# Rounding of the loaded mixer rows for the output projection during the neighbourhood-attention softmax: work split between engines and its semaphores

A Trainium2 kernel in raw Bass, reviewed for correctness before it was run.

## The reference

~~~python
import jax, jax.numpy as jnp
from jax import lax
import numpy as np
D_MODEL = 2048
BATCH = 1
SEQ = 512
DEPTH = 1
GRID_W = 64
CTX_LEN = 256
MLA_HEADS = 6
MLA_NOPE = 128
MLA_ROPE = 64
MLA_V = 128
MLA_Q_LORA = 512
MLA_KV_LORA = 256
ML_HEADS = 4
ML_DH = 192
ML_CHUNK = 64
ML_CONV = 3
NA_HEADS = 4
NA_DH = 128
NA_KR = 8
NA_KC = 16
D_FF = 256 * ((8 * D_MODEL // 3 + 255) // 256)
FFN_CONV = 3
ROPE_BASE = 10000.0
EPS = 1e-6
Q_BLOCK = 128
N_MOD = 6
MLA_W = MLA_HEADS * MLA_V
ML_W = ML_HEADS * ML_DH
NA_W = NA_HEADS * NA_DH
D_MIX = MLA_W + ML_W + NA_W
IN_SIZES = (MLA_Q_LORA, MLA_KV_LORA, MLA_ROPE, ML_W, ML_W, ML_W, ML_W, 2 * ML_HEADS, 2 * ML_HEADS, NA_W, NA_W, NA_W)
D_IN = sum(IN_SIZES)
IN_OFFSETS = tuple(sum(IN_SIZES[:i + 1]) for i in range(len(IN_SIZES) - 1))
kernel_name = 'hybrid_mla_mlstm_natten_convffn_dit'
def rmsnorm(x, g):
    xf = x.astype(jnp.float32)
    y = xf * lax.rsqrt(jnp.mean(xf * xf, axis=-1, keepdims=True) + EPS)
    return (y * g.astype(jnp.float32)).astype(x.dtype)
def dwconv(x, w, b):
    k = w.shape[0]
    pad = k // 2
    y = lax.conv_general_dilated(x, w[:, None, :].astype(x.dtype), (1,), [(pad, pad)],
                                 dimension_numbers=('NWC', 'WIO', 'NWC'), feature_group_count=x.shape[-1])
    return y + b
def axial_rope(n_tokens, dim):
    t = jnp.arange(n_tokens)
    row = (t // GRID_W).astype(jnp.float32)
    col = (t % GRID_W).astype(jnp.float32)
    n_freq = dim // 4
    inv = ROPE_BASE ** (-jnp.arange(n_freq, dtype=jnp.float32) / n_freq)
    ang = jnp.concatenate([row[:, None] * inv, col[:, None] * inv], axis=-1)
    return jnp.cos(ang), jnp.sin(ang)
def apply_rope(x, cos, sin):
    xp = x.astype(jnp.float32).reshape(x.shape[:-1] + (x.shape[-1] // 2, 2))
    x1, x2 = xp[..., 0], xp[..., 1]
    y = jnp.stack([x1 * cos - x2 * sin, x1 * sin + x2 * cos], axis=-1)
    return y.reshape(x.shape).astype(x.dtype)
def ada_mod(cond, w, b):
    return jnp.split(jax.nn.silu(cond) @ w + b, N_MOD, axis=-1)
def block_attention(q, k, v, scale):
    B, S, H, dq = q.shape
    dv = v.shape[-1]
    nb = S // Q_BLOCK
    qb = jnp.moveaxis(q.reshape(B, nb, Q_BLOCK, H, dq), 1, 0)
    def attend(qi):
        s = jnp.einsum('bqhd,bkhd->bhqk', qi, k).astype(jnp.float32) * scale
        p = jax.nn.softmax(s, axis=-1).astype(v.dtype)
        return jnp.einsum('bhqk,bkhd->bqhd', p, v)
    o = lax.map(attend, qb)
    return jnp.moveaxis(o, 0, 1).reshape(B, S, H * dv)
def mla_qkv(q_lat_in, kv_lat_in, k_rope_in, q_norm, kv_norm, w_uq, w_uk, w_uv, rope):
    B, S, _ = q_lat_in.shape
    q = (rmsnorm(q_lat_in, q_norm) @ w_uq).reshape(B, S, MLA_HEADS, MLA_NOPE + MLA_ROPE)
    c_kv = rmsnorm(kv_lat_in, kv_norm)
    k_nope = (c_kv @ w_uk).reshape(B, S, MLA_HEADS, MLA_NOPE)
    v = (c_kv @ w_uv).reshape(B, S, MLA_HEADS, MLA_V)
    q_nope, q_rope = q[..., :MLA_NOPE], q[..., MLA_NOPE:]
    k_rope = k_rope_in
    if rope is not None:
        cos, sin = rope
        q_rope = apply_rope(q_rope, cos[:, None, :], sin[:, None, :])
        k_rope = apply_rope(k_rope, cos, sin)
    k_rope = jnp.broadcast_to(k_rope[:, :, None, :], (B, S, MLA_HEADS, MLA_ROPE))
    return (jnp.concatenate([q_nope, q_rope], axis=-1), jnp.concatenate([k_nope, k_rope], axis=-1), v)
def mlstm_prepare(q_in, k_in, v_in, o_in, i_in, f_in, conv_w, conv_b, i_bias, f_bias):
    B, S, _ = q_in.shape
    qk = jax.nn.silu(dwconv(jnp.concatenate([q_in, k_in], axis=-1), conv_w, conv_b))
    def heads(a):
        return a.reshape(B, S, ML_HEADS, ML_DH).transpose(0, 2, 1, 3).astype(jnp.float32)
    def gates(a, bias):
        return (a.reshape(B, S, 2, ML_HEADS) + bias).astype(jnp.float32).transpose(2, 0, 3, 1)
    q = heads(qk[..., :ML_W])
    k = heads(qk[..., ML_W:]) * (ML_DH ** -0.5)
    v = heads(v_in)
    log_i = gates(i_in, i_bias)
    log_f = jax.nn.log_sigmoid(gates(f_in, f_bias))
    o = jax.nn.sigmoid(o_in)
    return q, k, v, log_i, log_f, o
def mlstm_scan(q, k, v, log_i, log_f, state):
    B, H, S, d = q.shape
    L = ML_CHUNK
    nc = S // L
    def chunks(a):
        return jnp.moveaxis(a.reshape((B, H, nc, L) + a.shape[3:]), 2, 0)
    lower = jnp.tril(jnp.ones((L, L), dtype=bool))
    def step(carry, inp):
        C, n, m = carry
        qc, kc, vc, li, lf = inp
        b = jnp.cumsum(lf, axis=-1)
        dmat = jnp.where(lower, b[..., :, None] - b[..., None, :] + li[..., None, :], -jnp.inf)
        g = b + m[..., None]
        m_t = jnp.maximum(g, dmat.max(axis=-1))
        w_loc = jnp.exp(dmat - m_t[..., None])
        w_st = jnp.exp(g - m_t)
        a = jnp.einsum('bhtd,bhsd->bhts', qc, kc) * w_loc
        num = w_st[..., None] * jnp.einsum('bhvd,bhtd->bhtv', C, qc) + jnp.einsum('bhts,bhsv->bhtv', a, vc)
        den = w_st * jnp.einsum('bhd,bhtd->bht', n, qc) + a.sum(axis=-1)
        h = num / jnp.maximum(jnp.abs(den), jnp.exp(-m_t))[..., None]
        b_end = b[..., -1]
        e_log = b_end[..., None] - b + li
        m_new = jnp.maximum(b_end + m, e_log.max(axis=-1))
        decay = jnp.exp(b_end + m - m_new)
        e = jnp.exp(e_log - m_new[..., None])
        C_new = decay[..., None, None] * C + jnp.einsum('bhs,bhsv,bhsd->bhvd', e, vc, kc)
        n_new = decay[..., None] * n + jnp.einsum('bhs,bhsd->bhd', e, kc)
        return (C_new, n_new, m_new), h
    state, h = lax.scan(step, state, (chunks(q), chunks(k), chunks(v), chunks(log_i), chunks(log_f)))
    return state, jnp.moveaxis(h, 0, 2).reshape(B, H, S, d)
def mlstm_bidirectional(ctx_in, lat_in):
    qc, kc, vc, lic, lfc, oc = ctx_in
    ql, kl, vl, lil, lfl, ol = lat_in
    B, H, _, d = ql.shape
    h_ctx = jnp.zeros_like(qc)
    h_lat = jnp.zeros_like(ql)
    for direction in range(2):
        if direction == 1:
            flip = lambda a: jnp.flip(a, axis=2)
        else:
            flip = lambda a: a
        init = (jnp.zeros((B, H, d, d), jnp.float32), jnp.zeros((B, H, d), jnp.float32), jnp.zeros((B, H), jnp.float32))
        st_ctx, hc = mlstm_scan(flip(qc), flip(kc), flip(vc), flip(lic[direction]), flip(lfc[direction]), init)
        _, hl = mlstm_scan(flip(ql), flip(kl), flip(vl), flip(lil[direction]), flip(lfl[direction]), st_ctx)
        h_ctx = h_ctx + flip(hc)
        h_lat = h_lat + flip(hl)
    def merge(h, o):
        return (h.transpose(0, 2, 1, 3).reshape(o.shape) * o).astype(o.dtype)
    return merge(h_ctx, oc), merge(h_lat, ol)
def neighbourhood_attention(q, k, v, k_ctx, v_ctx, rpb):
    B, S, H, d = q.shape
    rows = S // GRID_W
    kr = min(NA_KR, rows)
    kc = NA_KC
    scale = d ** -0.5
    qg = q.reshape(B, rows, GRID_W, H, d)
    kg = k.reshape(B, rows, GRID_W, H, d)
    vg = v.reshape(B, rows, GRID_W, H, d)
    cols = jnp.arange(GRID_W)
    col_idx = jnp.clip(cols - kc // 2, 0, GRID_W - kc)[:, None] + jnp.arange(kc)[None, :]
    dc = col_idx - cols[:, None] + (NA_KC - 1)
    n_loc = kr * kc
    def one_row(r):
        r0 = jnp.clip(r - kr // 2, 0, rows - kr)
        kn = lax.dynamic_slice_in_dim(kg, r0, kr, axis=1)[:, :, col_idx]
        vn = lax.dynamic_slice_in_dim(vg, r0, kr, axis=1)[:, :, col_idx]
        qr = lax.dynamic_index_in_dim(qg, r, axis=1, keepdims=False)
        dr = r0 + jnp.arange(kr) - r + (NA_KR - 1)
        bias = rpb[:, dr[None, :, None], dc[:, None, :]].astype(jnp.float32)
        s_loc = jnp.einsum('bqhd,brqchd->bhqrc', qr, kn).astype(jnp.float32) * scale + bias
        s_ctx = jnp.einsum('bqhd,bkhd->bhqk', qr, k_ctx).astype(jnp.float32) * scale
        s = jnp.concatenate([s_loc.reshape(B, H, GRID_W, n_loc), s_ctx], axis=-1)
        p = jax.nn.softmax(s, axis=-1).astype(v.dtype)
        p_loc = p[..., :n_loc].reshape(B, H, GRID_W, kr, kc)
        return (jnp.einsum('bhqrc,brqchd->bqhd', p_loc, vn)
                + jnp.einsum('bhqk,bkhd->bqhd', p[..., n_loc:], v_ctx))
    o = lax.map(one_row, jnp.arange(rows))
    return jnp.moveaxis(o, 0, 1).reshape(B, S, H * d)
def token_mixers(hn_ctx, hn_lat, w_in, mla_q_norm, mla_kv_norm, mla_w_uq, mla_w_uk, mla_w_uv,
                 ml_conv_w, ml_conv_b, ml_i_bias, ml_f_bias, na_rpb, w_out, rope, need_ctx_out):
    pc = jnp.split(hn_ctx @ w_in, IN_OFFSETS, axis=-1)
    pl = jnp.split(hn_lat @ w_in, IN_OFFSETS, axis=-1)
    mq_c, mk_c, mv_c = mla_qkv(pc[0], pc[1], pc[2], mla_q_norm, mla_kv_norm, mla_w_uq, mla_w_uk, mla_w_uv, None)
    mq_l, mk_l, mv_l = mla_qkv(pl[0], pl[1], pl[2], mla_q_norm, mla_kv_norm, mla_w_uq, mla_w_uk, mla_w_uv, rope)
    mla_scale = (MLA_NOPE + MLA_ROPE) ** -0.5
    mla_lat = block_attention(mq_l, jnp.concatenate([mk_c, mk_l], axis=1), jnp.concatenate([mv_c, mv_l], axis=1), mla_scale)
    ml_ctx, ml_lat = mlstm_bidirectional(
        mlstm_prepare(pc[3], pc[4], pc[5], pc[6], pc[7], pc[8], ml_conv_w, ml_conv_b, ml_i_bias, ml_f_bias),
        mlstm_prepare(pl[3], pl[4], pl[5], pl[6], pl[7], pl[8], ml_conv_w, ml_conv_b, ml_i_bias, ml_f_bias))
    def na_heads(a):
        return a.reshape(a.shape[0], a.shape[1], NA_HEADS, NA_DH)
    nq_c, nk_c, nv_c = na_heads(pc[9]), na_heads(pc[10]), na_heads(pc[11])
    na_lat = neighbourhood_attention(na_heads(pl[9]), na_heads(pl[10]), na_heads(pl[11]), nk_c, nv_c, na_rpb)
    out_lat = jnp.concatenate([mla_lat, ml_lat, na_lat], axis=-1) @ w_out
    if not need_ctx_out:
        return None, out_lat
    mla_ctx = block_attention(mq_c, mk_c, mv_c, mla_scale)
    na_ctx = block_attention(nq_c, nk_c, nv_c, NA_DH ** -0.5)
    out_ctx = jnp.concatenate([mla_ctx, ml_ctx, na_ctx], axis=-1) @ w_out
    return out_ctx, out_lat
def conv_ffn(hn, w_up, conv_w, conv_b, w_down):
    u = dwconv(hn @ w_up, conv_w, conv_b)
    gate, val = jnp.split(u, 2, axis=-1)
    return (jax.nn.silu(gate) * val) @ w_down
def setup_inputs(seed: int = 0) -> dict:
    key = jax.random.key(seed)
    ks = jax.random.split(key, 25)
    f32 = jnp.float32
    L = DEPTH
    def nrm(i, shape, scale):
        return jax.random.normal(ks[i], shape, f32) * scale
    return {
        'x': nrm(0, (BATCH, SEQ, D_MODEL), 1.0),
        'c': nrm(1, (BATCH, D_MODEL), 1.0),
        'ctx': nrm(2, (BATCH, CTX_LEN, D_MODEL), 1.0),
        'c_ctx': nrm(3, (D_MODEL,), 1.0),
        'ada_w': nrm(4, (L, D_MODEL, N_MOD * D_MODEL), 0.5 * D_MODEL ** -0.5),
        'ada_b': nrm(5, (L, N_MOD * D_MODEL), 0.02),
        'norm1_g': 1.0 + nrm(6, (L, D_MODEL), 0.02),
        'norm2_g': 1.0 + nrm(7, (L, D_MODEL), 0.02),
        'w_in': nrm(8, (L, D_MODEL, D_IN), D_MODEL ** -0.5),
        'mla_q_norm': 1.0 + nrm(9, (L, MLA_Q_LORA), 0.02),
        'mla_kv_norm': 1.0 + nrm(10, (L, MLA_KV_LORA), 0.02),
        'mla_w_uq': nrm(11, (L, MLA_Q_LORA, MLA_HEADS * (MLA_NOPE + MLA_ROPE)), MLA_Q_LORA ** -0.5),
        'mla_w_uk': nrm(12, (L, MLA_KV_LORA, MLA_HEADS * MLA_NOPE), MLA_KV_LORA ** -0.5),
        'mla_w_uv': nrm(13, (L, MLA_KV_LORA, MLA_HEADS * MLA_V), MLA_KV_LORA ** -0.5),
        'ml_conv_w': nrm(14, (L, ML_CONV, 2 * ML_W), ML_CONV ** -0.5),
        'ml_conv_b': nrm(15, (L, 2 * ML_W), 0.02),
        'ml_i_bias': nrm(16, (L, 2, ML_HEADS), 0.1),
        'ml_f_bias': jnp.linspace(3.0, 6.0, ML_HEADS, dtype=f32) + nrm(17, (L, 2, ML_HEADS), 0.1),
        'na_rpb': nrm(18, (L, NA_HEADS, 2 * NA_KR - 1, 2 * NA_KC - 1), 0.1),
        'w_out': nrm(19, (L, D_MIX, D_MODEL), D_MIX ** -0.5),
        'ffn_w_up': nrm(20, (L, D_MODEL, 2 * D_FF), D_MODEL ** -0.5),
        'ffn_conv_w': nrm(21, (L, FFN_CONV, 2 * D_FF), FFN_CONV ** -0.5),
        'ffn_conv_b': nrm(22, (L, 2 * D_FF), 0.02),
        'ffn_w_down': nrm(23, (L, D_FF, D_MODEL), D_FF ** -0.5),
        'final_norm_g': 1.0 + nrm(24, (D_MODEL,), 0.02),
    }
def reference(x, c, ctx, c_ctx, ada_w, ada_b, norm1_g, norm2_g, w_in, mla_q_norm, mla_kv_norm,
              mla_w_uq, mla_w_uk, mla_w_uv, ml_conv_w, ml_conv_b, ml_i_bias, ml_f_bias, na_rpb, w_out,
              ffn_w_up, ffn_conv_w, ffn_conv_b, ffn_w_down, final_norm_g):
    rope = axial_rope(x.shape[1], MLA_ROPE)
    h = x
    hc = ctx
    for l in range(DEPTH):
        last = l == DEPTH - 1
        sh1, sc1, g1, sh2, sc2, g2 = ada_mod(c[:, None, :], ada_w[l], ada_b[l])
        sh1c, sc1c, g1c, sh2c, sc2c, g2c = ada_mod(c_ctx[None, :], ada_w[l], ada_b[l])
        hn_lat = rmsnorm(h, norm1_g[l]) * (1.0 + sc1) + sh1
        hn_ctx = rmsnorm(hc, norm1_g[l]) * (1.0 + sc1c) + sh1c
        mix_ctx, mix_lat = token_mixers(hn_ctx, hn_lat, w_in[l], mla_q_norm[l], mla_kv_norm[l], mla_w_uq[l],
                                        mla_w_uk[l], mla_w_uv[l], ml_conv_w[l], ml_conv_b[l], ml_i_bias[l],
                                        ml_f_bias[l], na_rpb[l], w_out[l], rope, not last)
        h = h + g1 * mix_lat
        h = h + g2 * conv_ffn(rmsnorm(h, norm2_g[l]) * (1.0 + sc2) + sh2,
                              ffn_w_up[l], ffn_conv_w[l], ffn_conv_b[l], ffn_w_down[l])
        if not last:
            hc = hc + g1c * mix_ctx
            hc = hc + g2c * conv_ffn(rmsnorm(hc, norm2_g[l]) * (1.0 + sc2c) + sh2c,
                                     ffn_w_up[l], ffn_conv_w[l], ffn_conv_b[l], ffn_w_down[l])
    return rmsnorm(h, final_norm_g)
_drawn_inputs = setup_inputs
def setup_inputs(seed=0):
    import zlib
    import numpy as np
    out = dict(_drawn_inputs(seed))
    spreads = {}
    factors = {'ctx': 3.367,
     'ada_b': 2.983,
     'norm1_g': 8.0,
     'norm2_g': 8.0,
     'mla_q_norm': 8.0,
     'mla_kv_norm': 8.0,
     'mla_w_uq': 3.843,
     'mla_w_uk': 4.146,
     'ml_conv_w': 2.955,
     'ml_conv_b': 64.0,
     'ml_i_bias': 28.896,
     'na_rpb': 8.0,
     'ffn_conv_b': 8.0,
     'final_norm_g': 8.212}
    for name, (base, spread) in spreads.items():
        noise = np.random.default_rng([zlib.crc32(name.encode()), seed]).standard_normal(out[name].shape)
        drawn = base * np.exp(spread * noise) if base else spread * noise
        out[name] = __import__('jax').numpy.asarray(drawn.astype(out[name].dtype))
    for name, factor in factors.items():
        out[name] = (out[name] * factor).astype(out[name].dtype)
    return out
~~~

## The kernel before

This version deadlocked:

~~~text
DeadlockException: Deadlock detected!
simulate(): machine quiescent with 27 timeline(s) still parked — deadlock:
  core 0 I-5142: parked on DeviceAcquire { device: Engine { engine: PE, component: WAIT_STAGE }, role: OTHER, parts: DeviceParts { mask: 65535, mode: 0 } }
  core 0 I-5142: parked on SemWait { wait: SyncWait { sync_type: semaphore, id: 249, ant_name: Some("c_turned_read_dve"), wait_mode: sem_ge_imm, wait_value: Some(10), wait_reg: None }, receive_overhead_ns: 29 }
  core 0 I-5143: parked on DeviceAcquire { device: Engine { engine: PE, component: WAIT_STAGE }, role: OTHER, parts: DeviceParts { mask: 65535, mode: 0 } }
  core 0 I-5144: parked on DeviceAcquire { device: Engine { engine: PE, component: WAIT_STAGE }, role: OTHER, parts: DeviceParts { mask: 65535, mode: 0 } }
  core 0 I-5145: parked on DeviceAcquire { device: Engine { engine: PE, component: WAIT_STAGE }, role: OTHER, parts: DeviceParts { mask: 65535, mode: 0 } }
  core 0 I-5146: parked on DeviceAcquire { device: Engine { engine: PE, component: WAIT_STAGE }, role: OTHER, parts: DeviceParts { mask: 65535, mode: 0 } }
  core 0 I-5147: parked on DeviceAcquire { device: Engine { engine: PE, component: WAIT_STAGE }, role: OTHER, parts: DeviceParts { mask: 65535, mode: 0 } }
  core 0 I-5149: parked on DeviceAcquire { device: Engine { engine: PE, component: WAIT_STAGE }, role: OTHER, parts: DeviceParts { mask: 65535, mode: 0 } }
[cut]
~~~

Parts that the change does not touch are left out, as marked.

~~~python
from contextlib import ExitStack
import concourse.bass as bass
from concourse import mybir
F32 = mybir.dt.float32
F32R = mybir.dt.float32r
ACT = mybir.ActivationFunctionType
ALU = mybir.AluOpType
AX_X = mybir.AxisListType.X
P = 128
DM, SEQ, CTX = 2048, 512, 256
TOK = SEQ + CTX
KT = DM // P
GRID_W = 64
ROWS = SEQ // GRID_W
MLA_H, NOPE, ROPE, MLA_V, Q_LORA, KV_LORA = 6, 128, 64, 128, 512, 256
ML_H, ML_D = 4, 192
ML_W = ML_H * ML_D
HALF = ML_D // 2
NA_H, NA_D, NA_KR, NA_KC = 4, 128, 8, 16
NA_W = NA_H * NA_D
DFF = 256 * ((8 * DM // 3 + 255) // 256)
FT = DFF // P
GROUPS = 4
GT = FT // GROUPS
MLA_SCALE = float(NOPE + ROPE) ** -0.5
NA_SCALE = float(NA_D) ** -0.5
ML_SCALE = float(ML_D) ** -0.5
EPS = 1e-6
NEG = -1e30
QT = SEQ // P
KEYT = TOK // P
RPB_W = 128
RPB_C0 = GRID_W - 1 - (NA_KC - 1)
SLAB_R = 2 * ROWS - 2
OFF = [0]
for _n in (Q_LORA, KV_LORA, ROPE, ML_W, ML_W, ML_W, ML_W, 2 * ML_H, 2 * ML_H, NA_W, NA_W, NA_W):
    OFF.append(OFF[-1] + _n)
O_QL, O_KV, O_KR, O_MQ, O_MK, O_MV, O_MO, O_I, O_F, O_NQ, O_NK, O_NV = OFF[:-1]
def _tiles(at, width):
    return [at + P * n for n in range(width // P)]
BOTH = _tiles(O_KV, KV_LORA) + [None] + _tiles(O_NK, NA_W) + _tiles(O_MK, ML_W) + _tiles(O_MV, ML_W) + _tiles(O_NV, NA_W)
LAT = _tiles(O_QL, Q_LORA) + _tiles(O_MQ, ML_W) + _tiles(O_MO, ML_W) + _tiles(O_NQ, NA_W)
IN_TILES = BOTH + LAT
NB, NI = len(BOTH), len(IN_TILES)
NFB = 4
FIRST = BOTH[:NFB] + LAT[:1]
LATER = BOTH[NFB:] + LAT[1:]
CONV = _tiles(O_MQ, ML_W) + _tiles(O_MK, ML_W)
VALS = _tiles(O_MV, ML_W) + _tiles(O_NV, NA_W)
V_COLS = P * len(VALS)
# ... lines 51 to 56 left out
KINDS = [kind_of(col) for col in LATER]
CONVS = [u for u, kind in enumerate(KINDS) if kind == "conv"]
VU = [u for u, kind in enumerate(KINDS) if kind == "value"]
def row_of(col):
    return P * IN_TILES.index(col)
R_KR = P * IN_TILES.index(None)
R_GATE = R_KR + ROPE
# ... lines 64 to 74 left out
GROUND = 210688
RING_F = 98304
T_W0 = 48768
T_X = 142976
QG_AT = 139264
SUMS_AT = 137216
def build_program(nc, A, out):
    outer = ExitStack()
    with outer:
        def sb(name, shape, dt=F32, ctx=outer):
            return ctx.enter_context(nc.sbuf_tensor(name, shape, dt))
        def ps(name, shape, ctx):
            return ctx.enter_context(nc.psum_tensor(name, shape, F32))
        def sem(name):
            return outer.enter_context(nc.semaphore(name))
        proj = nc.dram_tensor("proj", [NI * P, TOK], F32, kind="Internal").ap()
        mix = nc.dram_tensor("mix", [DM, SEQ], F32, kind="Internal").ap()
        vtok = nc.dram_tensor("vtok", [TOK, V_COLS], F32, kind="Internal").ap()
# ... lines 93 to 102 left out
        ground = Arena(nc, nc.sbuf_base, GROUND)
        lat = dict(wq=ground.at("a_w_uq", [P, Q_LORA // P, MLA_H * (NOPE + ROPE)], RING_F),
                   ql=ground.at("a_q_lat", [P, Q_LORA // P, SEQ], RING_F + 18432),
                   kl=ground.at("a_kv_lat", [P, KV_LORA // P, TOK], RING_F + 26624), gq=gq, gk=gk,
                   qg=ground.at("a_q_g_times", [P, Q_LORA // P, SEQ], QG_AT), sums=ground.at("a_square_sums", [P, SEQ], SUMS_AT),
                   w_ld=sem("a_weights_loaded"), q_ld=sem("a_q_loaded"), k_ld=sem("a_kv_loaded"), qg_ok=sem("a_q_g_done"),
                   sq_ok=sem("a_square_done"), qs_ok=sem("a_q_square_summed"))
        early = dict(x_hi=ground.at("x_hi", [P, KT, SEQ], T_X, F32R), x_lo=ground.at("x_lo", [P, KT, SEQ], T_X + 32768, F32R),
                     x_raw=ground.at("x_under_low", [P, KT, SEQ], T_X + 32768),
                     raw=ground.at("f_raw0", [P, KT, P], T_W0), w_hi=ground.at("f_hi0", [P, KT, P], T_W0 + 8192, F32R),
                     w_lo=ground.at("f_lo0", [P, KT, P], T_W0 + 16384, F32R),
                     w_ld=sem("f_w_loaded0"), hi_ok=sem("f_hi_done"), lo_ok=sem("f_lo_done"),
                     mh_ok=sem("o_mix_hi_done"), ml_ok=sem("o_mix_lo_done"))
        front = ExitStack()
        spent = []
        def front_sem(name):
            spent.append(front.enter_context(nc.semaphore(name)))
            return spent[-1]
        ends = stage_front(nc, A, sb, ps, front_sem, sem, proj, vtok, ones, eps, mod, bias_ada, g1col, g2col, gfcol, sc_ffn, lat)
        stage_mix(nc, A, sb, ps, sem, proj, vtok, mix, ones, eps, front, spent, ends, lat, early)
        stage_tail(nc, A, out, ground, ps, sem, ones, eps, mod, sc_ffn, gfcol, early)
def stage_front(nc, A, sb, ps, sem, pool_sem, proj, vtok, ones, eps, mod, bias_ada, g1col, g2col, gfcol, sc_ffn, lat):
    HB = KT // 2
    RING = 6
    NF = NFB + 1
    ORDER = (0, 2, 1, 3, 4)
    ends = []
    with ExitStack() as ctx:
# ... lines 131 to 205 left out
        REST = NI - NF
        PAIRS = REST // 2
        MID = (NB - NFB) // 2
# ... lines 209 to 217 left out
        with nc.Block() as block:
# ... lines 219 to 224 left out
            def _(sp):
# ... lines 226 to 252 left out
                sp.dma_start(lat["kl"][:, :, :], proj[r:r + KV_LORA, :].rearrange("(k p) t -> p k t", p=P)
                             ).then_inc(lat["k_ld"], 16)
            @block.gpsimd
            def _(pool):
                nc.gpsimd.memset(cs[:, :, :], 0.0).then_inc(const, 1)
                nc.gpsimd.memset(ones[:, :], 1.0).then_inc(const, 1)
                nc.gpsimd.memset(eps[:, :], EPS).then_inc(const, 1)
                pool.dma_start(g1col[:, :], A["norm1"]).then_inc(c_ld, 16)
                pool.dma_start(g2col[:, :], A["norm2"]).then_inc(c_ld, 16)
# ... lines 262 to 644 left out
SM_AT = 58368
ML_AT = 99840
RING_AT = ML_AT + 81920
WORK_AT = 47360
ARENA = 203776
NSM_AT = 80128
LOADED = (MLA_H * MLA_V + ML_W) // P
LOW_EARLY = 6
SLOTS_R = 5
ORDER_R = (4, 5, 0, 1, 2, 3)
def stage_mix(nc, A, sb, ps, sem, proj, vtok, mix, ones, eps, front, spent, ends, lat, early):
    rrow = nc.dram_tensor("rrow", [2 * ML_H, KEYT, SEQ], F32, kind="Internal").ap()
    em = nc.dram_tensor("em", [2 * ML_H, SEQ], F32, kind="Internal").ap()
    with ExitStack() as ctx:
# ... lines 659 to 675 left out
        mla = stage_mla(nc, A, arena, ps, sem, proj, ones, eps, ident, rqs, rows_st, front, spent, ends, ml, lat)
        stage_heads(nc, A, arena, ps, sem, proj, vtok, mix, ident, rqs, rows_st, mla, ml, na, early)
def stage_mla(nc, A, arena, ps, sem, proj, ones, eps, ident, rqs, rows_st, front, spent, ends, ml, lat):
    ccol, rrow, em = ml["ccol"], ml["rrow"], ml["em"]
    wq, ql, kl, gq, gk = (lat[n] for n in ("wq", "ql", "kl", "gq", "gk"))
    w_ld, q_ld, k_ld = (lat[n] for n in ("w_ld", "q_ld", "k_ld"))
    QK, KK = Q_LORA // P, KV_LORA // P
    HD = NOPE + ROPE
    PAIR = MLA_H // 2
    q_n = arena.at("a_q_nope", [P, MLA_H, SEQ], 0)
    q_r = arena.at("a_q_rope", [P, PAIR, SEQ], 12288)
    k_n = arena.at("a_k_nope", [P, MLA_H, TOK], 18432)
    k_r = arena.at("a_k_rope", [P, TOK], 36864)
    v = arena.at("a_v", [P, KEYT, MLA_H * MLA_V], 39936)
    qg, sums, qg_ok, sq_ok, qs_ok = (lat[n] for n in ("qg", "sums", "qg_ok", "sq_ok", "qs_ok"))
    sqk = arena.at("a_kv_sq", [P, KK, TOK], 64512)
    rk = arena.at("a_kv_rstd", [P, TOK], 70656)
    wk = arena.at("a_w_uk", [P, KK, MLA_H * NOPE], 75776)
    wv = arena.at("a_w_uv", [P, KK, MLA_H * MLA_V], 81920)
    rope = arena.at("a_rope", [P, 2, TOK], 88064)
    wr = [arena.at(f"a_w_rope{n}", [P, QK, MLA_H, ROPE], (58368, 196416)[n]) for n in range(2)]
    kr = [arena.at(f"a_kr_in{n}", [P, TOK], 129664 + 3072 * n) for n in range(2)]
    t1 = arena.at("a_t1", [P, TOK], 148096)
    rows = arena.at("l_rows", [36, 9, TOK], 151168)
    R = arena.at("l_r_rows", [36, KEYT, SEQ], 178816)
# ... lines 701 to 731 left out
    JOBS = [("qn", h) for h in range(MLA_H)] + [("qr", i) for i in range(PAIR)] + \
           [("kn", h) for h in range(MLA_H)] + [("v", n) for n in range(KEYT)]
    with ExitStack() as c2:
        pj = [ps(f"a_pj{n}", [P, 1024], c2) for n in range(2)]
        sum_ps = [ps("a_q_sum", [P, SEQ], c2), ps("a_kv_sum", [P, 1024], c2)]
        c_ps = ps("l_cps", [P, 512], c2)
        with nc.Block() as block:
            @block.sync
            def _(sp):
# ... lines 741 to 758 left out
                for d in range(2):
                    sp.dma_start(em[4 * d:4 * d + 4, :], emr[32 * d:32 * d + 4, :]).then_inc(rows_st, 16)
            @block.gpsimd
            def _(pool):
                nc.gpsimd.memset(rows[:, 0:2, :], 0.0).then_inc(zero, 1)
                pool.wait_ge(zero, 1)
                for d in range(2):
                    pool.dma_start(GI[32 * d:32 * d + 4, :], proj[R_GATE + 4 * d:R_GATE + 4 * d + 4, :]).then_inc(ld_g, 16)
                    pool.dma_start(GF[32 * d:32 * d + 4, :], proj[R_GATE + 8 + 4 * d:R_GATE + 12 + 4 * d, :]).then_inc(ld_g, 16)
                nc.gpsimd.memset(base[:, :, :], 0.0).then_inc(zero, 1)
                nc.gpsimd.memset(rows[:, 5:7, :], 0.0).then_inc(zero, 1)
                pool.wait_ge(w_ld, 16)
                for n in range(2):
                    if n == 1:
                        pool.wait_ge(r_ld, 160)
                    for m in range(2):
                        for k in range(QK):
                            src = wq[:, k, :].rearrange("p (h d) -> p h d", h=MLA_H)[:, :, NOPE + (n + m) % 2:HD:2]
                            nc.gpsimd.tensor_copy(wr[n][:, k, :, 32 * m:32 * m + 32], src).then_inc(wr_ok, 1)
            @block.scalar
            def _(act):
# ... lines 780 to 783 left out
                def read(j):
# ... lines 785 to 790 left out
                    else:
                        half = MLA_H * MLA_V // 2
                        nc.scalar.activation(v[:, n, :].rearrange("p (a c) -> p a c", a=2),
                                             pj[j % 2][:, :].rearrange("p (a c) -> p a c", a=2)[:, :, 0:half],
# ... lines 795 to 818 left out
            def _(dve):
# ... lines 820 to 843 left out
                then(nc.vector.tensor_tensor(L, L, E, ALU.add))
                then(nc.vector.scalar_tensor_tensor(L, GF, 0.0, L, ALU.min, ALU.subtract))
                dve.wait_ge(rt, 1)
                nc.vector.reciprocal(rqs[:, :], rqs[:, :]).then_inc(rs, 1)
# ... lines 848 to 861 left out
                for i in range(PAIR):
                    j = MLA_H + i
                    dve.wait_ge(up, j + 1)
                    nc.vector.tensor_tensor(q_r[:, i, :], pj[j % 2][:, 0:SEQ], rope[:, 0, 0:SEQ], ALU.mult).then_inc(rp, 1)
# ... lines 866 to 890 left out
                for st in range(KEYT):
                    early = st + T0 if st < QT else st - QT
                    nc.vector.tensor_tensor(
                        R[0:4, st, :].rearrange("r (t c) -> r t c", c=P), B[0:4, CTX:TOK].rearrange("r (t c) -> r t c", c=P),
                        base[0:4, T0:KEYT, early:early + 1].to_broadcast([4, QT, P]), ALU.add).then_inc(r_ok, 1)
                    late = KEYT - 1 - st
                    nc.vector.tensor_tensor(
# ... lines 898 to 904 left out
            def _(pe):
                for j, (kind, n) in enumerate(JOBS):
# ... lines 907 to 925 left out
                    for k in range(QK if kind[0] == "q" else KK):
# ... lines 927 to 940 left out
                        else:
                            half = MLA_H * MLA_V // 2
                            for m in range(2):
                                mm = nc.tensor.matmul(pj[j % 2][:, 512 * m:512 * m + half], kl[:, k, n * P:(n + 1) * P],
# ... lines 945 to 948 left out
                        pe.wait_ge(c_ok, 4)
                        for st in range(KEYT):
                            mm = nc.tensor.transpose(c_ps[:, st * 36:(st + 1) * 36], cnat[:, st * P:(st + 1) * P],
                                                     ident[0:36, 0:36])
                        mm.then_inc(ct, 1)
        front.close()
    return q_n, q_r, k_n, k_r, v
def stage_heads(nc, A, arena, ps, sem, proj, vtok, mix, ident, rqs, rows_st, mla, ml, na, early):
    with ExitStack() as ctx:
        banks = ps("m_banks", [P, 8, SEQ], ctx)
        def bank(a, n=1):
            return banks[:, a:a + n, :].rearrange("p a t -> p (a t)")
        q_n, q_r, k_n, k_r, v = mla
        def mla_score(mm, s, h, t):
            half = slice(ROPE * (h % 2), ROPE * (h % 2) + ROPE)
            for a, b in ((0, SEQ), (SEQ, TOK)):
                mm(s[:, a:b], q_n[:, h, t * P:(t + 1) * P], k_n[:, h, a:b], start=True, stop=False)
                last = mm(s[:, a:b], q_r[half, h // 2, t * P:(t + 1) * P], k_r[half, a:b], start=False, stop=True)
            return last
        def na_score(mm, s, h, t):
            for a, b in ((0, SEQ), (SEQ, TOK)):
                last = mm(s[:, a:b], na["q"][:, h, t * P:(t + 1) * P], na["k"][:, h, a:b], start=True, stop=True)
            return last
        def na_bias(h, t):
            return na["slab"][:, h, 2 * t:2 * t + ROWS, :].rearrange("p r c -> p (r c)")[:, ::-1]
        x_hi, x_lo, x_raw = early["x_hi"], early["x_lo"], early["x_raw"]
        w_hi, w_lo, w_raw = early["w_hi"], early["w_lo"], early["raw"]
        ml_ld = sem("l_operands_loaded")
        na_ld = sem("n2_loaded")
        nb_ld = sem("n2_bias_loaded")
        bb = sem("n2_bias_masked")
        mix_ld = [sem(f"o_mix_loaded{n}") for n in range(2)]
        mp_ok = sem("o_mix_front_hi_done")
        one = softmax(nc, arena, SM_AT, sem, "a", MLA_H, mla_score, v, lambda t: rqs[:, t:t + 1], None, ident, 2,
                      [bank(0, 2), bank(2, 2)], bank(4, 2), bank(6))
        two = mlstm(nc, arena, sem, ml, bank)
        three = softmax(nc, arena, NSM_AT, sem, "c", NA_H, na_score, na["v"], NA_SCALE, na_bias, ident, 3,
                        [bank(0, 2), bank(3, 2)], bank(5, 2), bank(2))
        with nc.Block() as block:
            @block.sync
            def _(sp):
                sp.wait_ge(rows_st, 64)
                for dst, at, w in ((ml["q"], O_MQ, SEQ), (ml["k"], O_MK, TOK), (ml["og"], O_MO, SEQ)):
                    r = row_of(at)
                    sp.dma_start(dst[:, :, :], proj[r:r + ML_W, 0:w].rearrange("(a p) t -> p a t", p=HALF)).then_inc(ml_ld, 16)
                for kt in range(KEYT):
                    sp.dma_start(ml["v"][:, kt, :, 0:HALF], vtok[kt * P:(kt + 1) * P, 0:ML_W].rearrange("p (a c) -> p a c", c=HALF)
                                 ).then_inc(ml_ld, 16)
                sp.dma_start(ml["causal"][:, :, :], A["causal"]).then_inc(two.c_ld, 16)
                sp.dma_start(ml["pick"][:, :], A["pick"]).then_inc(two.c_ld, 16)
                for n in range(SLOTS_R):
                    two.load_rows(sp, n)
                sp.wait_ge(one.o_ok, MLA_H)
                sp.wait_ge(one.oe_ok, MLA_H)
                two.load_floors(sp)
                parts = [(na["q"][:, :, :], proj[row_of(O_NQ):row_of(O_NQ) + NA_W, 0:SEQ].rearrange("(a p) t -> p a t", p=P), na_ld)]
                parts += [(na["k"][:, 2 * n:2 * n + 2, :], proj[row_of(O_NK) + 2 * n * P:row_of(O_NK) + (2 * n + 2) * P, :].rearrange(
                    "(a p) t -> p a t", p=P), na_ld) for n in range(2)]
                parts += [(na["v"][:, 2 * n:2 * n + 2, :], vtok.rearrange("(k p) c -> p k c", p=P)[:, 2 * n:2 * n + 2, ML_W:V_COLS],
                           na_ld) for n in range(3)]
                parts.append((na["win"][:, :], A["window"], nb_ld))
                for h in range(NA_H):
                    for r in range(2):
                        src = bass.AP(A["rpb"].tensor, (h * 2 * ROWS + 1 + r) * RPB_W + 1,
                                      [[1, GRID_W], [RPB_W, SLAB_R], [1, GRID_W]])
# ... lines 1014 to 1022 left out
                two.put(sp, ML_H - 1, mix)
                sp.dma_start(w_raw[:, :, :], A["w_out"][0:1, :, :, :].rearrange("o p k m -> (o p) k m")).then_inc(early["w_ld"], 16)
                sp.wait_ge(one.stored[0], 16 * (MLA_H // 2))
                sp.wait_ge(one.stored[1], 16 * (MLA_H // 2))
                rows = mix.rearrange("(k p) t -> p k t", p=P)
                half = MLA_H * MLA_V // P
                sp.dma_start(x_raw[:, 0:half, :], rows[:, 0:half, :]).then_inc(mix_ld[0], 16)
                sp.wait_ge(two.stored, 16 * ML_H)
                sp.dma_start(x_raw[:, half:LOADED, :], rows[:, half:LOADED, :]).then_inc(mix_ld[1], 16)
            @block.tensor
            def _(pe):
                def to_mlstm(u):
                    if u == 0:
                        pe.wait_ge(ml_ld, 16 * (3 + KEYT))
                        pe.wait_ge(one.e_ok, one.UNITS)
                    two.score(pe, u)
                one.tensor(pe, to_mlstm)
                pe.wait_ge(one.oe_ok, MLA_H)
                two.tensor(pe)
                def after(u):
                    if u in (3, 4):
                        two.spread(pe, ML_H - 1, u - 3)
                def ready(u):
                    if u == 0:
                        pe.wait_ge(na_ld, 16 * 6)
                    if u == 1:
                        pe.wait_ge(two.oe_ok, 4 * ML_H)
                three.tensor(pe, None, after, ready)
            @block.vector
            def _(dve):
                one.vector(dve)
                two.vector(dve)
                dve.wait_ge(bb, NA_H)
                def after(u):
                    two.finish(dve, u)
                    if u == 11:
                        dve.wait_ge(early["hi_ok"], 1)
                        nc.vector.tensor_tensor(w_lo[:, :, :], w_raw[:, :, :], w_hi[:, :, :].bitcast(F32),
                                                ALU.subtract).then_inc(early["lo_ok"], 1)
                    if u >= 12:
                        for k in range(2 * (u - 12), min(2 * (u - 12) + 2, LOW_EARLY)):
                            dve.wait_ge(mp_ok, k + 1)
                            nc.vector.tensor_tensor(x_lo[:, k, :], x_raw[:, k, :], x_hi[:, k, :].bitcast(F32),
                                                    ALU.subtract).then_inc(early["ml_ok"], 1)
                def head_low(h):
                    nc.vector.tensor_tensor(x_lo[:, LOADED + h, :], bank(2), x_hi[:, LOADED + h, :].bitcast(F32),
                                            ALU.subtract).then_inc(three.ol_ok, 1)
                three.vector(dve, after, head_low)
            @block.gpsimd
            def _(pool):
                one.gpsimd(pool)
                pool.wait_ge(one.o_ok, MLA_H)
                pool.wait_ge(one.oe_ok, MLA_H)
                def slab():
                    pool.wait_ge(nb_ld, 16 * (2 * NA_H + 1))
                    for a in range(NA_H):
                        nc.gpsimd.tensor_tensor(na["slab"][:, a, :, :], na["slab"][:, a, :, :],
                                                na["win"][:, :].unsqueeze(1).to_broadcast([P, SLAB_R, GRID_W]),
                                                ALU.add).then_inc(bb, 1)
                two.gpsimd(pool, slab)
                def after(u):
                    if u == 5:
                        two.added(pool, ML_H - 1)
                        two.gated(pool, ML_H - 1)
                    if u >= 10:
                        pool.wait_ge(mix_ld[0], 16)
                        nc.gpsimd.tensor_copy(x_hi[:, u - 10, :], x_raw[:, u - 10, :]).then_inc(mp_ok, 1)
                three.gpsimd(pool, after)
            @block.scalar
            def _(act):
                def head_out(h):
                    if h >= 2:
                        act.wait_ge(one.stored[h % 2], 16 * (h // 2))
                    nc.scalar.activation(one.o[h % 2][:, :], bank(6), ACT.Copy).then_inc(one.oe_ok, 1)
                    act.wait_ge(one.oe_ok, h + 1)
                    act.dma_start(mix[h * P:(h + 1) * P, :], one.o[h % 2][:, :]).then_inc(one.stored[h % 2], 16)
                def drain(u):
                    two.weights(act, u)
                one.scalar(act, head_out, drain)
                two.scalar(act)
                for n in range(2):
                    act.wait_ge(one.stored[n], 16 * (MLA_H // 2))
                def head_high(h):
                    if h == 0:
                        act.wait_ge(two.hg_ok, 2 * ML_H)
                    nc.scalar.activation(x_hi[:, LOADED + h, :], bank(2), ACT.Copy).then_inc(three.oe_ok, 1)
                def after(u):
                    if u == 10:
                        act.wait_ge(early["w_ld"], 16)
                        nc.scalar.activation(w_hi[:, :, :], w_raw[:, :, :], ACT.Copy).then_inc(early["hi_ok"], 1)
                    if u >= 12:
                        for k in range(MLA_H + 2 * (u - 12), min(MLA_H + 2 * (u - 12) + 2, LOADED)):
                            if k == MLA_H:
                                act.wait_ge(mix_ld[1], 16)
                            nc.scalar.activation(x_hi[:, k, :], x_raw[:, k, :], ACT.Copy).then_inc(early["mh_ok"], 1)
                three.scalar(act, head_high, None, after)
class Engines:
    pass
def softmax(nc, arena, at, sem, tag, heads, score, v, scale, bias, ident, lag, s_ps, t_ps, o_ps):
    D = P
    UNITS = heads * QT
    pr = [arena.at(f"{tag}_prob{n}", [P, TOK], at + 3072 * n) for n in range(lag)]
    at += 3072 * lag
    pn = [arena.at(f"{tag}_normed{n}", [P, TOK], at + 3072 * n) for n in range(lag)]
    at += 3072 * lag
    pT = [arena.at(f"{tag}_probT{n}", [P, KEYT, SEQ], at + 12288 * n) for n in range(2)]
    at += 24576
    mx, nm, rsum, rinv = (arena.at(f"{tag}_{n}", [P, UNITS], at + 96 * i) for i, n in enumerate(("max", "negmax", "sum", "inv")))
    at += 384
    sc = [arena.at(f"{tag}_score{n}", [P, TOK], at + 3072 * n) for n in range(2)] if bias else None
    f = Engines()
    f.UNITS = UNITS
    f.o = None if bias else [arena.at(f"{tag}_out{n}", [P, SEQ], at + 2048 * n) for n in range(2)]
    s_ok = sem(f"{tag}_scored")
    b_ok = sem(f"{tag}_biased")
    mx_ok = sem(f"{tag}_max_done")
    nm_ok = sem(f"{tag}_negmax_done")
    e_ok = f.e_ok = sem(f"{tag}_exp_done")
    r_ok = sem(f"{tag}_inv_done")
    n_ok = sem(f"{tag}_normed")
    t_ok = sem(f"{tag}_turned")
    ta_ok = sem(f"{tag}_turned_read_act")
    tv_ok = sem(f"{tag}_turned_read_dve")
    o_ok = f.o_ok = sem(f"{tag}_head_done")
# ... lines 1147 to 1182 left out
    def vector(dve, after=None, head_low=None):
# ... lines 1184 to 1226 left out
        if head_low:
            low(heads - 1)
    def gpsimd(pool, after=None):
        for u in range(UNITS):
            pool.wait_ge(r_ok, u + 1)
            if u >= lag:
                pool.wait_ge(t_ok, u - lag + 1)
            nc.gpsimd.tensor_scalar(pn[u % lag][:, :], pr[u % lag][:, :], rinv[:, u:u + 1], None, ALU.mult).then_inc(n_ok, 1)
            if after:
                after(u)
    def scalar(act, head_out, drain=None, after=None):
# ... lines 1238 to 1267 left out
        out(heads - 1)
    f.tensor, f.vector, f.gpsimd, f.scalar = tensor, vector, gpsimd, scalar
    return f
def mlstm(nc, arena, sem, ml, bank):
    ORDER = ORDER_R
    UNITS = ML_H * KEYT
    SLOTS = SLOTS_R
    AHEAD = 3
# ... lines 1276 to 1281 left out
    DEN = slice(HALF, P)
# ... lines 1283 to 1319 left out
    def put(sp, h, mix):
        sp.wait_ge(hg_ok, 2 * (h + 1))
        r = MLA_H * MLA_V + h * ML_D
        sp.dma_start(mix[r:r + ML_D, :].rearrange("(a p) t -> p a t", p=HALF), ho[:, :, :]).then_inc(stored, 16)
    def added(pool, h):
        if h >= 1:
            pool.wait_ge(stored, 16 * h)
        for n in range(2):
            pool.wait_ge(h_ok, 4 * h + 3 + n)
            nc.gpsimd.tensor_tensor(ho[:, n, :], num[0:HALF, n, :], num[0:HALF, 2 + n, :], ALU.add).then_inc(ha_ok, 1)
    def gated(pool, h):
        for n in range(2):
            pool.wait_ge(ha_ok, 2 * h + n + 1)
            nc.gpsimd.tensor_tensor(ho[:, n, :], ho[:, n, :], og[:, 2 * h + n, :], ALU.mult).then_inc(hg_ok, 1)
    def gpsimd(pool, extra):
        nc.gpsimd.memset(v[:, :, :, HALF:P].rearrange("p k a c -> p (k a) c"), 1.0).then_inc(z_ok, 1)
        nc.gpsimd.memset(dinv[:, :, :], 0.0).then_inc(z_ok, 1)
        pool.wait_ge(c_ld, 32)
        def mask(n):
            st, s = ORDER[n % KEYT], n % SLOTS
            pool.wait_ge(r_ld[s], 32 * (n // SLOTS + 1))
            a = ring[s][:, st * P:(st + 2) * P]
            nc.gpsimd.tensor_tensor(a, a, causal[:, :, :].rearrange("p d c -> p (d c)"), ALU.add).then_inc(mk_ok, 1)
        for i in range(2, KEYT):
            mask(i)
# ... lines 1345 to 1480 left out
    f.score, f.spread = score, spread
    f.tensor, f.vector, f.gpsimd, f.scalar = tensor, vector, gpsimd, scalar
    return f
def stage_tail(nc, A, out, ground, ps, sem, ones, eps, mod, sc_ffn, gfcol, early):
    UP = 2 * GT
    PER = UP + KT
    SLOTS = GT + 1
    with ExitStack() as ctx:
        u_hi = ground.at("f_u_hi", [P, SLOTS, SEQ], 0, F32R)
        raw = [early["raw"], ground.at("f_raw1", [P, KT, P], 24576)]
        w_hi = [early["w_hi"], ground.at("f_hi1", [P, KT, P], 32768, F32R)]
        y = [ground.at("f_gate", [P, SEQ], 40960), ground.at("f_val", [P, SEQ], 43008)]
        ssum = ground.at("f_square_sum", [P, SEQ], 45056)
# ... lines 1494 to 1496 left out
        u_lo = ground.at("f_u_lo", [P, SLOTS, SEQ], 106112, F32R)
        w_lo = [early["w_lo"], ground.at("f_lo1", [P, KT, P], 130688, F32R)]
        full = [ground.at(f"f_full{n}", [P, SEQ], 138880 + 2048 * n) for n in range(2)]
        x_hi, x_lo, x_raw = early["x_hi"], early["x_lo"], early["x_raw"]
        rstd = ssum[:, :]
        sq = [y[0][:, :], y[1][:, :]]
# ... lines 1503 to 1509 left out
        x_ld = [sem(f"o_x_loaded{n}") for n in range(2)]
        mh_ok, ml_ok = early["mh_ok"], early["ml_ok"]
        conv_ld = sem("f_conv_loaded")
        sq_ok = sem("f_square_done")
# ... lines 1514 to 1519 left out
        hl = sem("f_hn_lo_done")
        w_ld = [early["w_ld"], sem("f_w_loaded1")]
        hi_ok, lo_ok = early["hi_ok"], early["lo_ok"]
        mm_ok = sem("f_mm_done")
        mid_ok = sem("f_conv_middle")
# ... lines 1525 to 1536 left out
        HALF_T = SEQ // 2
        EARLY, LATE = slice(0, HALF_T), slice(HALF_T, SEQ)
        SUM_AT = 4
# ... lines 1540 to 1552 left out
        with nc.Block() as block:
# ... lines 1554 to 1558 left out
            def _(sp):
# ... lines 1560 to 1594 left out
                sp.wait_ge(stored, 96)
            @block.gpsimd
            def _(pool):
                pool.wait_ge(lo_ok, F0 + 2)
                pool.wait_ge(hi_ok, F0 + 3)
                nc.gpsimd.tensor_tensor(w_lo[0][:, :, :], raw[0][:, :, :], w_hi[0][:, :, :].bitcast(F32),
                                        ALU.subtract).then_inc(lo_ok, 1)
            def split_hi(act, t, s, i, kt):
# ... lines 1603 to 1620 left out
            def high(act, n):
                k, at, f = item(n)
                act.wait_ge(xn, n + 1)
                nc.scalar.activation(x_hi[:, k, at], f, ACT.Identity, bias=mod[:, 3 * KT + k, 0:1]).then_inc(hh, 1)
            def middle(act, g, j, s):
                t, n = up_tile(g, j) + s, GT * g + j
# ... lines 1627 to 1729 left out
                col = bass.ds(2 * n + s, 1)
                dve.wait_ge(mid_ok, 2 * n + s + 1)
                nc.vector.scalar_tensor_tensor(y[s][:, 1:SEQ], src[:, 0:SEQ - 1], conv[:, col, 0:1].rearrange(
                    "p a b -> p (a b)"), y[s][:, 1:SEQ], ALU.mult, ALU.add).then_inc(left_ok, 1)
                dve.wait_ge(left_ok, 2 * n + s + 1)
                nc.vector.scalar_tensor_tensor(y[s][:, 0:SEQ - 1], src[:, 1:SEQ], conv[:, col, 2:3].rearrange(
                    "p a b -> p (a b)"), y[s][:, 0:SEQ - 1], ALU.mult, ALU.add).then_inc(ev_ok, 1)
            def add(dve, t, m, s, group):
                dve.wait_ge(mm_ok, t + 1)
                ht = h[:, bass.ds(m, 1), :].rearrange("p a t -> p (a t)")
                nc.vector.scalar_tensor_tensor(ht, pt[s][:, :], mod[:, bass.ds(group * KT + m, 1), 0:1].rearrange(
                    "p a b -> p (a b)"), ht, ALU.mult, ALU.add).then_inc(ev_ok, 1)
            def add_square(dve, n, q, s):
                dve.wait_ge(sq_ok, q + 1)
                dve.wait_ge(acc, n + 1)
                nc.vector.tensor_tensor(ssum[:, :], ssum[:, :], sq[s], ALU.add).then_inc(acc, 1)
            def add_half(dve, m, at, done, group, read):
                dve.wait_ge(*done)
                src = (pt if at is EARLY else pb)[m % 2]
                nc.vector.scalar_tensor_tensor(h[:, m, at], src[:, 0:HALF_T], mod[:, group * KT + m, 0:1], h[:, m, at],
                                               ALU.mult, ALU.add).then_inc(read, 1)
            def add_square_half(dve, m, at, squared, summed):
                dve.wait_ge(sq_ok, squared)
                dve.wait_ge(acc, summed)
                nc.vector.tensor_tensor(ssum[:, at], ssum[:, at], sq[m % 2][:, at], ALU.add).then_inc(acc, 1)
            def invert(dve, n, at):
                dve.wait_ge(rt, n)
                nc.vector.reciprocal(rstd[:, at], rstd[:, at]).then_inc(rs, 1)
                dve.wait_ge(rs, n)
            @block.vector
            def _(dve):
                for k in range(LOW_EARLY, LOADED):
                    dve.wait_ge(mh_ok, k - MLA_H + 1)
                    nc.vector.tensor_tensor(x_lo[:, k, :], x_raw[:, k, :], x_hi[:, k, :].bitcast(F32),
                                            ALU.subtract).then_inc(ml_ok, 1)
                nc.vector.memset(ssum[:, :], 0.0).then_inc(acc, 1)
                def out_pair(i):
                    split_lo(dve, 2 * i + 1, 1, KT)
                    if isinstance(i, int) and i == 0:
                        dve.wait_ge(x_ld[0], 16)
                    add(dve, 2 * i, 2 * i, 0, 2)
                    add_square(dve, 2 * i, 2 * i, 0)
                    split_lo(dve, 2 * i + 2, 0, KT)
                    add(dve, 2 * i + 1, 2 * i + 1, 1, 2)
                    add_square(dve, 2 * i + 1, 2 * i + 1, 1)
                out_pair(0)
                out_pair(1)
                dve.wait_ge(x_ld[1], 16)
                with dve.Fori(2, KT // 2 - 1) as i:
                    out_pair(i)
                def first_low(s):
                    dve.wait_ge(hi_ok, F0 + 1 + s)
                    nc.vector.tensor_tensor(first_lo[s][:, :, :], first_raw[s][:, :, :], first_hi[s][:, :, :].bitcast(F32),
                                            ALU.subtract).then_inc(lo_ok, 1)
                split_lo(dve, KT - 1, 1, KT)
                first_low(0)
                add_half(dve, KT - 2, EARLY, (half_ok, 1), 2, read_ok)
                first_low(1)
                add_square_half(dve, KT - 2, EARLY, KT - 1, KT - 1)
                add_half(dve, KT - 1, EARLY, (half_ok, 2), 2, read_ok)
                add_square_half(dve, KT - 1, EARLY, KT, KT)
                invert(dve, 1, EARLY)
                def normed(n):
                    k, at, f = item(n)
                    if n >= 4:
# ... lines 1795 to 1797 left out
                def low(n):
                    k, at, f = item(n)
                    dve.wait_ge(hh, n + 1)
                    nc.vector.scalar_tensor_tensor(x_lo[:, k, at], f, mod[:, 3 * KT + k, 0:1],
                                                   x_hi[:, k, at].bitcast(F32), ALU.add, ALU.subtract).then_inc(hl, 1)
                for n in range(2 * KT):
                    if n == 2:
# ... lines 1805 to 1887 left out
            def product(pe, t, s, slots, v_hi, v_lo, first=False, late=None, read=None):
# ... lines 1889 to 1893 left out
                for k, c in enumerate(slots):
                    if first and k < LOADED:
                        pe.wait_ge(ml_ok, k + 1)
                    if late and k == len(slots) - 1:
# ... lines 1898 to 1920 left out
            def first_pair(pe):
                for n in range(2 * KT):
# ... lines 1923 to 1926 left out
                    for s in range(2):
                        if n == 0:
                            pe.wait_ge(lo_ok, F0 + 1 + s)
                        for m, (w, v) in enumerate(((first_hi, x_hi), (first_hi, x_lo), (first_lo, x_hi))):
                            mm = nc.tensor.matmul(pf[s][:, at], w[s][:, k, :], v[:, k, at], start=(k == 0 and m == 0),
                                                  stop=(k == KT - 1 and m == 2))
# ... lines 1933 to 1935 left out
            def _(pe):
                every = range(KT)
                product(pe, 0, 0, every, x_hi, x_lo, True)
                product(pe, 1, 1, every, x_hi, x_lo)
                with pe.Fori(1, KT // 2 - 1) as i:
                    product(pe, 2 * i, 0, every, x_hi, x_lo)
                    product(pe, 2 * i + 1, 1, every, x_hi, x_lo)
                half_products(pe, KT - 2, every, x_hi, x_lo, lambda: sum_half(pe, 1, EARLY, KT + 1))
                first_pair(pe)
                for s in range(2):
                    product(pe, up_tile(0, 1) + s, s, every, x_hi, x_lo, read=(read_ok, 1 + s))
                def ups(g):
                    with pe.Fori(1 if g else 2, GT) as j:
                        for s in range(2):
                            product(pe, up_tile(g, j) + s, s, every, x_hi, x_lo)
                ups(0)
                for g in range(GROUPS):
                    if g + 1 < GROUPS:
                        for s in range(2):
                            product(pe, up_tile(g + 1, 0) + s, s, every, x_hi, x_lo)
                    slots = [slot(g, j) for j in range(GT)]
                    if g + 1 < GROUPS:
# ... lines 1958 to 2031 left out
def kernel(**inputs):
# ... lines 2033 to 2037 left out
    A = {n: nc.dram_tensor(f"in_{n}", v.shape, mybir.dt.from_np(v.dtype), kind="ExternalInput").ap()
         for n, v in arrays.items()}
    out = nc.dram_tensor("out_T", (DM, SEQ), F32, kind="ExternalOutput").ap()
# ... lines 2041 to 2044 left out
~~~

## The change

The mixer output is read back into `x_raw` and split into a rounded high part `x_hi` and a remainder `x_lo`, both built in the gaps of the neighbourhood-attention softmax. This version moves the first six high-part copies from GpSimd to ScalarE. ScalarE then makes all twelve copies in order, three per unit from unit 11, and counts them on `mh_ok` alone. VectorE forms the first six low parts behind that count in units 12 to 14, and the other six at the start of the tail.

~~~diff
--- before.py
+++ after.py
@@ -977,9 +977,8 @@
         na_ld = sem("n2_loaded")
         nb_ld = sem("n2_bias_loaded")
         bb = sem("n2_bias_masked")
         mix_ld = [sem(f"o_mix_loaded{n}") for n in range(2)]
-        mp_ok = sem("o_mix_front_hi_done")
         one = softmax(nc, arena, SM_AT, sem, "a", MLA_H, mla_score, v, lambda t: rqs[:, t:t + 1], None, ident, 2,
                       [bank(0, 2), bank(2, 2)], bank(4, 2), bank(6))
         two = mlstm(nc, arena, sem, ml, bank)
         three = softmax(nc, arena, NSM_AT, sem, "c", NA_H, na_score, na["v"], NA_SCALE, na_bias, ident, 3,
@@ -1060,9 +1059,9 @@
                         nc.vector.tensor_tensor(w_lo[:, :, :], w_raw[:, :, :], w_hi[:, :, :].bitcast(F32),
                                                 ALU.subtract).then_inc(early["lo_ok"], 1)
                     if u >= 12:
                         for k in range(2 * (u - 12), min(2 * (u - 12) + 2, LOW_EARLY)):
-                            dve.wait_ge(mp_ok, k + 1)
+                            dve.wait_ge(early["mh_ok"], k + 1)
                             nc.vector.tensor_tensor(x_lo[:, k, :], x_raw[:, k, :], x_hi[:, k, :].bitcast(F32),
                                                     ALU.subtract).then_inc(early["ml_ok"], 1)
                 def head_low(h):
                     nc.vector.tensor_tensor(x_lo[:, LOADED + h, :], bank(2), x_hi[:, LOADED + h, :].bitcast(F32),
@@ -1083,11 +1082,8 @@
                 def after(u):
                     if u == 5:
                         two.added(pool, ML_H - 1)
                         two.gated(pool, ML_H - 1)
-                    if u >= 10:
-                        pool.wait_ge(mix_ld[0], 16)
-                        nc.gpsimd.tensor_copy(x_hi[:, u - 10, :], x_raw[:, u - 10, :]).then_inc(mp_ok, 1)
                 three.gpsimd(pool, after)
             @block.scalar
             def _(act):
                 def head_out(h):
@@ -1109,10 +1105,12 @@
                 def after(u):
                     if u == 10:
                         act.wait_ge(early["w_ld"], 16)
                         nc.scalar.activation(w_hi[:, :, :], w_raw[:, :, :], ACT.Copy).then_inc(early["hi_ok"], 1)
-                    if u >= 12:
-                        for k in range(MLA_H + 2 * (u - 12), min(MLA_H + 2 * (u - 12) + 2, LOADED)):
+                    if u >= 11:
+                        for k in range(3 * (u - 11), min(3 * (u - 11) + 3, LOADED)):
+                            if k == 0:
+                                act.wait_ge(mix_ld[0], 16)
                             if k == MLA_H:
                                 act.wait_ge(mix_ld[1], 16)
                             nc.scalar.activation(x_hi[:, k, :], x_raw[:, k, :], ACT.Copy).then_inc(early["mh_ok"], 1)
                 three.scalar(act, head_high, None, after)
@@ -1758,9 +1756,9 @@
                 dve.wait_ge(rs, n)
             @block.vector
             def _(dve):
                 for k in range(LOW_EARLY, LOADED):
-                    dve.wait_ge(mh_ok, k - MLA_H + 1)
+                    dve.wait_ge(mh_ok, k + 1)
                     nc.vector.tensor_tensor(x_lo[:, k, :], x_raw[:, k, :], x_hi[:, k, :].bitcast(F32),
                                             ALU.subtract).then_inc(ml_ok, 1)
                 nc.vector.memset(ssum[:, :], 0.0).then_inc(acc, 1)
                 def out_pair(i):
~~~

## The check

The check is the build for the chip, then a run in the instruction-level simulator with its race detector on. The run must end, and the outputs must be finite and agree with the reference within bounds. The ways it can end:

A. it passes
B. a data race: two accesses to the same memory (SBUF, PSUM or DRAM) that nothing orders, a PSUM bank conflict among them
C. a semaphore race: a wait that different increments can meet, or an increment or clear that is not ordered with a wait and can change what the wait sees
D. deadlock or hang: instructions wait on each other for ever, whether the build finds the cycle, the simulator stops, or the run times out
E. NaN or inf turns up in an output or on the way
F. wrong values: finite, but they differ from the reference by more than the check allows
G. a read of memory that was never written or still holds another tile's data, or an access out of bounds
H. the build refuses the kernel: no space, an operand or instruction that the hardware rules do not allow, or a check of the builder such as low-precision accumulation
I. the chip stops the program with an error

## The review, before the run

**Why the earlier version stopped.** VectorE in `after(14)` waited for `mp_ok` 6. GpSimd gave that only in its unit 15, which opens with `pool.wait_ge(r_ok, u + 1)`, so 16. VectorE produces the reciprocal of unit 15 later than its `after(14)`. GpSimd's unit 13 also needs `t_ok` 11. That needs unit 10 turned, which is where TensorE was parked, on `c_turned_read_dve` 10. The cycle runs between VectorE and GpSimd, with TensorE waiting for VectorE. The change removes the GpSimd edge.

**Counts.** `LOADED` is (768 + 768) / 128 = 12.
- ScalarE makes k = 0–2 at u = 11, 3–5 at 12, 6–8 at 13 and 9–11 at 14. At u = 15 the range is `range(12, 12)`, which is empty. `mh_ok` ends at 12.
- VectorE takes k = 0, 1 at u = 12 (needs 2), 2, 3 at 13 (needs 4) and 4, 5 at 14 (needs 6). The needed counts come from ScalarE's u = 11, 12 and 12.
- The tail takes k = 6..11 with `mh_ok` at `k + 1`, 7 to 12, all signalled in the earlier block.
- `ml_ok` reaches 12 in k order, so `pe.wait_ge(ml_ok, k + 1)` keeps its meaning.

**New wait cycle?** ScalarE's copies wait only for DMAs.
- `mix_ld[0]` is issued after `two.put(sp, ML_H - 1, mix)` (`hg_ok` 8, GpSimd unit 5), and after `one.stored`, which ScalarE has already waited for.
- `mix_ld[1]` adds only `two.stored`.
- VectorE `after(12)` and `after(13)` depend on ScalarE `after(11)` and `after(12)`. This is the same one-unit distance as the existing `hi_ok` pair, VectorE 11 on ScalarE 10.
- ScalarE's unit 12 should need the maximum of unit 12 and a turned tile near unit 9. TensorE had already passed unit 9 in the dump.

The softmax bodies of VectorE and ScalarE are not shown. A head boundary falls near units 11–12. A cycle would need ScalarE's output of head 1 to wait for a product that TensorE issues only after turning unit 10. That would be a long delay after unit 7, and is unlikely. This place deserves the least trust.

**`x_raw` and `x_lo` share bytes.** Both sit at `T_X + 32768`. VectorE overwrites slice k only after `mh_ok` k + 1, which ScalarE raises when its read of that slice completes. ScalarE waited for the load first, so VectorE's own read of `x_raw` is ordered after the DMA through the same semaphore. The second load fills slices 6–11 and does not touch those being rewritten.

**`x_hi[0..5]` has a new writer.** These bytes may overlap old mLSTM operands.
- TensorE's reads of them precede its later score matmuls, and ScalarE consumes results of those by unit 11.
- GpSimd's last gating is covered by `act.wait_ge(two.hg_ok, 2 * ML_H)` in `head_high(0)`, before unit 11.
- TensorE's later reads of `x_hi` are covered by `ml_ok`, since VectorE waited for `mh_ok` before raising it.

**Semaphores.** `mh_ok` has one producer, in order, so no count can be met by a different set of increments. Each `mix_ld` counts one DMA. No visible line still uses `mp_ok`, which was local to `stage_heads`. A tail line outside the view that waits on `mh_ok` with the old numbering is the other unseen risk.

**Numerics and legality.** ScalarE `ACT.Copy` into the F32R tile is what slices 6–11 already used. The high part is rounded the same way, and the remainder is taken against the stored value. Shapes are `[P, SEQ]` in SBUF on both sides, with no PSUM operand added. Every slice 0–11 is written before it is read.

Chances: A 0.81, B 0.06, C 0.02, D 0.07, E 0.005, F 0.02, G 0.005, H 0.005, I 0.005.

Forecast: A

## The result

The version passed the check. It also gave the right result on a Trainium2 chip.

## Why

**What the earlier stop rests on.** The deadlocked version is the only failed run shown. Its printed dump has TensorE parked on `c_turned_read_dve` at 10, a count VectorE raises. The VectorE and GpSimd lines are cut off, so the rest is inferred from the code.

GpSimd made `mp_ok` k + 1 in `after(k + 10)`, at the end of its unit k + 10. Each of these units opens with `pool.wait_ge(r_ok, u + 1)` and `pool.wait_ge(t_ok, u - lag + 1)`, with lag 3.

VectorE needed `mp_ok` 2, 4 and 6 in `after(12)`, `after(13)` and `after(14)`. Those counts belong to GpSimd units 11, 13 and 15, and units 13 and 15 are not earlier than the VectorE unit that waits on them.

In code order, VectorE's `dve.wait_ge(mp_ok, k + 1)` must stand before its tenth turned read, since that read was still missing. GpSimd's copy stands behind that unit's `r_ok` and `t_ok` waits. If TensorE's parked work is the turn of unit 10, then `t_ok` 11 was missing and GpSimd could not enter unit 13. VectorE would then wait for GpSimd, GpSimd for VectorE's `r_ok`, and TensorE for VectorE.

**Why the new waits end.** ScalarE now makes three copies per unit from unit 11, so `mh_ok` reaches 3, 6, 9 and 12 at units 11 to 14. VectorE needs 2, 4 and 6, which come from ScalarE's units 11, 12 and 12. The copies themselves wait only for `mix_ld`. The run ended, so the softmax bodies contain no cycle with these edges.

Two copies per unit from unit 11 would give 10 in the five units left of 16. The tail's waits for 11 and 12 would then never be met (not run).

**`x_raw` under `x_lo`.** Both tiles start at `T_X + 32768`. VectorE overwrites loaded slice k only after a wait for `mh_ok` k + 1 (`dve.wait_ge(early["mh_ok"], k + 1)` for the first six), and ScalarE raises that count when its read of slice k completes. Without that wait, nothing in the lines shown would keep the overwrite of the first six slices behind the read; a wait left on `mp_ok`, which no visible line would raise any more, would not be met (neither was run).

**The two loads.** `half` is 768 // 128 = 6, equal to `MLA_H`. The single wait at `k == 0` therefore covers slices 0 to 5, and the one at `k == MLA_H` covers the rest. VectorE has no `mix_ld` wait of its own; it inherits the order through `mh_ok`.

**The new writer of `x_hi[0..5]`.** If those bytes overlap mLSTM operands, GpSimd's last gating must come first. The sync engine issues the `mix_ld[0]` load after `two.put(sp, ML_H - 1, mix)`, which waits for `hg_ok` 8, and ScalarE waits for that load.

**The tail's numbering.** With all twelve copies on `mh_ok`, slice k is count k + 1. The old `k - MLA_H + 1` would accept slice 0's count for slice 6 and leave the order to the block boundary or to waits that are not shown (not run).

**Not settled.** The dump does not say in which unit VectorE was parked. No run shows whether a smaller change would have sufficed, or what the extra ScalarE work costs.

## On a chip

A simulator pass leaves open real DMA completion timing: the Trainium skill's page on DMA bandwidth and descriptors says that only the full count of 16 means all data has landed, and the code waits for 16 on a separate semaphore for each of the two loads. It also leaves open whether ScalarE's copy into an F32R tile rounds the same way on the chip, for which no skill page is shown. The chip run gave the right result.

## The review in hindsight

The forecast was right. The deciding step was the count of `mh_ok` against each wait, together with "ScalarE's copies wait only for DMAs": that shows the GpSimd edge gone and every count that VectorE needs in units 12 to 14 made one or two ScalarE units earlier.

The account of the earlier stop has a real slip: "VectorE in `after(14)` waited for `mp_ok` 6." The same paragraph says GpSimd's unit 13 lacked `t_ok` 11. Unit 13 is the one that makes `mp_ok` 4, which VectorE needs already in `after(13)`. On those numbers VectorE could not have reached `after(14)`. Counting k + 10 for each `mp_ok` value would have shown it. That the change removes the GpSimd edge does not depend on the slip.

The ordering of GpSimd's gating before the new `x_hi` writes was rested on `head_high(0)`. The `mix_ld[0]` wait gives it more directly, because the load follows `two.put`.

## What to carry to other kernels

When work is tucked into the gaps of a pipelined loop, write down for each wait the producer's trip that meets it, and what that trip itself waits for at its head. A producer trip no earlier than the consumer's is suspect when its head wait leads back to the consumer. When two semaphores are merged into one, recount every wait in later stages as well, and check that the last trip still reaches the final count.
